# Multi-layer network with sparse attention, gated linear attention, mLSTM and MLPs

A Trainium2 kernel in Tile, and a series of changes to it. Each change is traced through the code, then its result is given.

The kernel keeps 512 tokens of width 1024 in SBUF and runs several mixing layers, each followed by a feed-forward block. The large projections work on operands split into a high and a low F32R part: ScalarE writes the high part, VectorE or GpSimd the remainder, and TensorE accumulates high·high, high·low and low·high in PSUM. In the feed-forward blocks `proj_seven` forms a 2-by-2 block product from seven block products, using sums of inputs from `x_sums` and sums of weights from `w_sums`. PSUM is shared as eight banks under the tags `a`, `t`, `s` and `o` with 3, 2, 2 and 1 slots. Tile derives all semaphores from the recorded reads and writes, and gives a slot to its next tile only after every access to the earlier one.

## The inputs

The reference program's inputs, by name, type and shape:

~~~text
x: float32 [1, 512, 1024]
positions: int32 [1, 512]
a_w_in: float32 [1, 1024, 2120]
a_w_o: float32 [1, 1024, 1024]
b_w_in: float32 [1, 1024, 3088]
b_w_a2: float32 [1, 16, 512]
b_b_a: float32 [1, 512]
b_g_norm: float32 [1, 256]
b_w_o: float32 [1, 1024, 1024]
ln_mix_g: float32 [2, 1024]
ln_mix_b: float32 [2, 1024]
mlp_w_up: float32 [2, 1024, 4096]
mlp_w_down: float32 [2, 4096, 1024]
ln_mlp_g: float32 [2, 1024]
ln_mlp_b: float32 [2, 1024]
c_2: float32 [1, 1024]
w_ada_2: float32 [1, 1024, 6144]
b_ada_2: float32 [1, 6144]
norm_mix_g_2: float32 [1, 1024]
w_in_2: float32 [1, 1024, 2832]
q_norm_g_2: float32 [1, 64]
k_norm_g_2: float32 [1, 64]
conv_w_2: float32 [1, 5, 1024]
conv_b_2: float32 [1, 1024]
gate_b_2: float32 [1, 16]
mlstm_norm_g_2: float32 [1, 512]
w_out_2: float32 [1, 1024, 1024]
norm_ffn_g_2: float32 [1, 1024]
w_gate_2: float32 [1, 1024, 2816]
w_up_2: float32 [1, 1024, 2816]
w_down_2: float32 [1, 2816, 1024]
final_norm_g_2: float32 [1024]
~~~

## The kernel

This version passes the check below. Parts that the changes do not touch are left out, as marked.

~~~python
from contextlib import ExitStack, contextmanager
import numpy as np
import concourse.bass as bass
import concourse.tile as tile
from concourse import mybir
from concourse.masks import make_identity
from concourse._compat import with_exitstack
F32 = mybir.dt.float32
F32R = mybir.dt.float32r
I32 = mybir.dt.int32
AF = mybir.ActivationFunctionType
ALU = mybir.AluOpType
AX = mybir.AxisListType
PSUM = bass.MemoryType.PSUM
ORDER_A = "S2 V S3 V S1 Q0 B1 Q0 A00 A10 Q1 A11 B2 A20 A01 B3 Q1 A30 X A21 O O O A31 O".split()
ORDER_2 = [x.split() for x in ("VM VM AQ AQ KV W KV C",
                               "A1 A3 A2 C A0 C C OG",
                               "OG G M00 M01 F N00 N01 M10 F M11 N10 F N11 M20 M21 F N20 N21 F M30 N30 M31 F N31 F F")]
P = 128
S = 512
NT = S // P
D = 1024
KB = D // P
ALPHA = 4.0 ** 0.25
NEG = -1.0e30
TAKEN = -3.0e38
TWO_PI = 2.0 * np.pi
class Net:
    def __init__(self, ctx, tc, ins, out):
        self.tc, self.nc, self.ins, self.out = tc, tc.nc, ins, out
        nc = self.nc
        self.cp = ctx.enter_context(tc.tile_pool(name="cp", bufs=1))
        self.wp = ctx.enter_context(tc.tile_pool(name="wp", bufs=2))
        self.sp = ctx.enter_context(tc.tile_pool(name="sp", bufs=4))
        self.pp = ctx.enter_context(tc.tile_pool(name="pp", bufs=2, space=PSUM))
        self.new_xt()
        self.xh = self.cp.tile([P, KB, S], F32R, name="xT_hi")
        self.xl = self.cp.tile([P, KB, S], F32R, name="xT_lo")
        self.ident = self.cp.tile([P, P], F32, name="ident")
        make_identity(nc, self.ident)
        self.identr = self.cp.tile([P, P], F32R, name="identr")
# ... lines 42 to 44 left out
        self.share = True
    def new_xt(self):
        self.xt = self.cp.tile([P, NT, D], F32, tag="xt", name="x_tok")
    @contextmanager
    def urgent(self):
        was = self.tc.cur_priority
        self.tc.cur_priority = start = -1000000 + self.nurgent
        yield
        self.nurgent += self.tc.cur_priority - start
        self.tc.cur_priority = was
    def const(self, val):
        if val not in self.epst:
            t = self.cp.tile([P, 1], F32, name=f"c{len(self.epst)}")
            self.nc.vector.memset(t, float(val))
            self.epst[val] = t
        return self.epst[val]
    def mm(self, ps, lt, rt, first, last):
        self.nc.tensor.matmul(ps, lt, rt, start=first, stop=last)
    def mm3(self, ps, lh, ll, rh, rl, first, last):
        self.mm(ps, lh, rh, first, False)
        self.mm(ps, lh, rl, False, False)
        self.mm(ps, ll, rh, False, last)
    def lo(self, out, x, hi, eng=None):
        (eng or self.nc.vector).tensor_tensor(out, x, hi.bitcast(F32), op=ALU.subtract)
    def hi(self, out, x):
        self.nc.scalar.activation(out, x, AF.Copy)
    def split(self, hi, lo, x):
        self.hi(hi, x)
        self.lo(lo, x, hi)
    def bank(self, tag="t", dt=F32):
        return self.pp.tile([P, 512], dt, tag=tag, bufs={"a": 3, "t": 2, "s": 2, "o": 1}[tag], name="ps_" + tag)
    def wraw(self, srcs, kb, n, name="w"):
        with self.urgent():
            raw = self.wp.tile([P, 2048], F32, tag="raw", name=name + "r")[:, : kb * n]
            rv = raw.rearrange("p (k n) -> p k n", k=kb)
            for psl, ap in srcs:
                self.nc.sync.dma_start(rv[psl], ap)
        return raw, rv
    def wsplit(self, raw, kb, n, name="w", pieces=2):
        with self.urgent():
            wh = self.wp.tile([P, 2048], F32R, tag="wh", name=name + "h")[:, : kb * n]
            wl = self.wp.tile([P, 2048], F32R, tag="wl", name=name + "l")[:, : kb * n]
            step = -(-kb // pieces)
            for i, k0 in enumerate(range(0, kb, step)):
                sl = slice(k0 * n, min(kb, k0 + step) * n)
                self.hi(wh[:, sl], raw[:, sl])
                self.lo(wl[:, sl], raw[:, sl], wh[:, sl], self.nc.gpsimd if i % 2 and self.share else self.nc.vector)
        return (wh.rearrange("p (k n) -> p k n", k=kb), wl.rearrange("p (k n) -> p k n", k=kb))
    def wchunk(self, w, r0, kb, c0, n):
        return self.wcols(w, r0, kb, [(c0, n)])
    def wcols(self, w, r0, kb, cols):
        n = sum(m for _, m in cols)
        with self.urgent():
            raw = self.wp.tile([P, 2048], F32, tag="raw", name="wr")[:, : kb * n]
            rv = raw.rearrange("p (k n) -> p k n", k=kb)
            o = 0
            for c0, m in cols:
                self.nc.sync.dma_start(rv[:, :, o : o + m], w[r0 : r0 + kb * P, c0 : c0 + m].rearrange("(k p) n -> p k n", p=P))
                o += m
        return self.wsplit(raw, kb, n)
    def wchunk4(self, w, r0, c0):
        return self.wchunk(w, r0, 4, c0, 512)
    def wheads(self, w, r0, c0):
        raw, _ = self.wraw([(slice(64 * b, 64 * b + 64), w[r0 + b * 256 : r0 + b * 256 + 256, c0 : c0 + 512]
                             .rearrange("(r d) n -> d r n", d=64)) for b in range(2)], 4, 512)
        return self.wsplit(raw, 4, 512)
    def proj_tok(self, *args, **kw):
        for _ in self.proj_steps(*args, **kw):
            pass
    def proj_steps(self, ah, al, chunks, n, evac, tiles=range(NT), serial=False, tags="a"):
# ... lines 115 to 117 left out
        for t0 in ([[t] for t in tiles] if serial else [tiles] if nck == 1 else [tiles[i : i + 2] for i in range(0, len(tiles), 2)]):
            ps = {}
            for ci in range(nck):
                if ci not in got:
                    got[ci] = chunks[ci]()
                wh, wl, ks = got[ci]
                for t in t0:
                    if ci == 0:
                        ps[t] = self.bank(tags[t % len(tags)])
                    ts = slice(t * P, (t + 1) * P)
                    prods = [(x(k)[:, ts], wh[:, j, :]) for j, k in enumerate(ks) for x in (ah, al)]
                    prods += [(ah(k)[:, ts], wl[:, j, :]) for j, k in enumerate(ks)]
                    for i, (x, y) in enumerate(prods):
                        self.mm(ps[t][:, :n], x, y, ci == 0 and i == 0, ci == nck - 1 and i == len(prods) - 1)
                    if ci == nck - 1:
                        evac(t, ps[t][:, :n])
            yield
    def xk(self):
        return lambda k: self.xh[:, k, :], lambda k: self.xl[:, k, :]
    def wtok(self, w, *cols, r0=0):
        def mk(i):
            return lambda: (*self.wcols(w, r0 + i * 512, 4, cols), list(range(4 * i, 4 * i + 4)))
        return [mk(i) for i in range(2)]
    def proj_feat(self, w, c0, nblk, evac):
        for b0 in range(0, nblk, 2):
            self.proj_pairs([(w, c0 + b0 * P, lambda b, ps: evac(b0 + b, ps))])
    def proj_pairs(self, pairs):
        xh, xl = self.xh, self.xl
        work = []
        for i, (w, c0, evac) in enumerate(pairs):
            wh, wl = self.wchunk(w, 0, KB, c0, 2 * P)
            work += [(wh, wl, b, self.bank("aaao"[2 * i + b] if len(pairs) == 2 else "a"), evac) for b in range(2)]
        parts = [slice(0, S // 2), slice(S // 2, S)] if len(pairs) == 2 else [slice(0, S)]
        for part in parts:
            for wh, wl, b, ps, evac in work:
                sl = slice(b * P, (b + 1) * P)
                for k in range(KB):
                    self.mm3(ps[:, part], wh[:, k, sl], wl[:, k, sl], xh[:, k, part], xl[:, k, part], k == 0, k == KB - 1)
                if part is parts[-1]:
                    evac(b, ps)
    def x_sums(self, pool):
        nc = self.nc
        th = pool.tile([P, 4, 4, S // 2], F32R, tag="th", name="th")
        tl = pool.tile([P, 4, 4, S // 2], F32R, tag="tl", name="tl")
        q = lambda x, k, t: x[:, 4 * k : 4 * k + 4, t * (S // 2) : (t + 1) * (S // 2)].bitcast(F32)
        h, l = lambda k, t: q(self.xh, k, t), lambda k, t: q(self.xl, k, t)
        tt = nc.vector.tensor_tensor
        tmp = pool.tile([P, 4, S // 2], F32, name="eu")
        f3, f1 = (pool.tile([P, 4, S // 2], F32, tag="eo", name="xsum", bufs=2) for _ in range(2))
        for f, a, b in ((f3, (1, 1), (0, 1)), (f1, (0, 0), (0, 1))):
            tt(f, h(*a), h(*b), op=ALU.subtract)
            tt(tmp, l(*a), l(*b), op=ALU.subtract)
            tt(f, f, tmp, op=ALU.add)
        self.split(th[:, 0], tl[:, 0], f1)
        self.split(th[:, 2], tl[:, 2], f3)
        tt(f3, f3, h(0, 0), op=ALU.add)
        tt(f3, f3, l(0, 0), op=ALU.add)
        nc.scalar.activation(th[:, 1], f3, AF.Copy, scale=-1.0)
        nc.vector.scalar_tensor_tensor(tl[:, 1], f3, -1.0, th[:, 1].bitcast(F32), op0=ALU.mult, op1=ALU.subtract)
        tt(f3, f3, h(1, 0), op=ALU.subtract)
        tt(f3, f3, l(1, 0), op=ALU.subtract)
        self.split(th[:, 3], tl[:, 3], f3)
        return th, tl
    def w_sums(self, pool, w, c0):
        nc = self.nc
        raw, _ = self.wraw([(slice(None), w[:, c0 : c0 + 2 * P].rearrange("(k p) n -> p k n", p=P))], KB, 2 * P)
        v = raw.rearrange("p (h k f n) -> p h k f n", h=2, k=4, f=2)
        with self.urgent():
            wh = self.wp.tile([P, 2048], F32R, tag="wh", name="wh")
            wl = self.wp.tile([P, 2048], F32R, tag="wl", name="wl")
            sh = [pool.tile([P, 4, 2, P], F32R, tag="wsh", name="wsh", bufs=3) for _ in range(2)]
            sl = [pool.tile([P, 4, 2, P], F32R, tag="wsl", name="wsl", bufs=3) for _ in range(2)]
            tt = nc.vector.tensor_tensor
            q4 = lambda x: x.rearrange("p (k n) -> p k n", k=4)
            a11, a21, a12, a22 = v[:, 0, :, 0], v[:, 0, :, 1], v[:, 1, :, 0], v[:, 1, :, 1]
            self.hi(q4(wh[:, 0:512]), a11)
            self.hi(wh[:, 512:1536], raw[:, 1024:2048])
            self.lo(q4(wl[:, 0:512]), a11, q4(wh[:, 0:512]))
            self.lo(wl[:, 512:1536], raw[:, 1024:2048], wh[:, 512:1536])
            tt(a22, a22, a21, op=ALU.add)
            tt(a21, a21, a11, op=ALU.add)
            tt(a11, a11, a22, op=ALU.add)
            tt(a12, a12, a11, op=ALU.add)
            for i in range(2):
                self.hi(sh[i], v[:, i])
                self.lo(sl[i], v[:, i], sh[i])
        b = [x[:, 512:1536].rearrange("p (k f n) -> p k f n", k=4, f=2) for x in (wh, wl)]
        a = [q4(x[:, 0:512]) for x in (wh, wl)]
        part = lambda i, f: (sh[i][:, :, f], sl[i][:, :, f])
        return {"A11": a, "A12": [x[:, :, 0] for x in b], "A22": [x[:, :, 1] for x in b],
                "S2": part(0, 0), "S3": part(0, 1), "S4": part(1, 0), "S1": part(1, 1)}
    def proj_seven(self, pool, w, c0, xs, first):
        nc = self.nc
        ws = self.w_sums(pool, w, c0)
        th, tl = xs
        H = S // 2
        raw = lambda k, t: [x[:, 4 * k : 4 * k + 4, t * H : (t + 1) * H] for x in (self.xh, self.xl)]
        ts = lambda i: [x[:, i] for x in (th, tl)]
        b0, b1, b2 = (self.bank("a") for _ in range(3))
        prods = [("A11", raw(0, 0), b0[:, :H]), ("S1", ts(0), b1[:, :H]), ("S3", ts(2), b1[:, H:]), ("A12", raw(1, 0), b0[:, H:]),
                 ("S2", ts(1), b0[:, :H]), ("S4", raw(1, 1), b2[:, :H]), ("A22", ts(3), b2[:, H:])]
        eo = pool.tile([P, 4, H], F32, tag="eo", name="eo", bufs=2)
        eu = pool.tile([P, 4, H], F32, name="eu")
        two = lambda b: b.rearrange("p (a n) -> p a n", a=2)
        tt = nc.vector.tensor_tensor
        for name, (xh, xl), ps in prods:
            wh, wl = ws[name]
            for k in range(4):
                self.mm(ps, wh[:, k], xh[:, k], k == 0, False)
                self.mm(ps, wh[:, k], xl[:, k], False, False)
            for k in range(4):
                self.mm(ps, wl[:, k], xh[:, k], False, k == 3)
            if name == "A11":
                nc.scalar.activation(eo[:, 3], ps, AF.Copy)
            elif name == "S2":
                tt(eu[:, 0:2], eo[:, 3:4].to_broadcast([P, 2, H]), two(b0), op=ALU.add)
                nc.scalar.activation(eo[:, 0], eu[:, 1], first)
                tt(eu[:, 2:4], eu[:, 0:1].to_broadcast([P, 2, H]), two(b1), op=ALU.add)
                tt(eo[:, 3], eu[:, 3], b1[:, :H], op=ALU.add)
        tt(eo[:, 1:3], eu[:, 2:4], two(b2), op=ALU.add)
        return eo
    def transpose_half(self, src, oh, ol, t, half):
        ps = self.bank()
        for j in range(4):
            self.nc.tensor.transpose(ps[:, j * P : (j + 1) * P], src[:, j * P : (j + 1) * P], self.ident)
        pv = ps.rearrange("p (k n) -> p k n", k=4)
        sl = (slice(None), slice(4 * half, 4 * half + 4), slice(t * P, (t + 1) * P))
        self.split(oh[sl], ol[sl], pv)
    def bcast_row(self, dst, row):
        self.nc.sync.dma_start(dst, row.unsqueeze(0).to_broadcast([P, row.shape[0]]))
    def ln_stats(self, src, st, h):
        self.nc.vector.bn_stats(st[:, h, :], src[:, h * 512 : (h + 1) * 512])
    def ln_tile(self, src, st, t, g, b, parts=True):
        nc, sp = self.nc, self.sp
        mv = sp.tile([P, 2], F32, name="mv")
        nc.vector.bn_aggr(mv, st)
        sd = sp.tile([P, 1], F32, name="sd")
        nc.scalar.activation(sd, mv[:, 1:2], AF.Sqrt, bias=self.const(1e-5), scale=1.0)
        rs = sp.tile([P, 1], F32, name="rs")
        nc.vector.reciprocal(rs, sd)
        for h in range(2):
            sl = slice(h * 512, (h + 1) * 512)
            x = self.xt[:, t, sl]
            nc.vector.scalar_tensor_tensor(x, src[:, sl], mv[:, 0:1], g[:, sl], op0=ALU.subtract, op1=ALU.mult)
            nc.vector.scalar_tensor_tensor(x, x, rs, b[:, sl], op0=ALU.mult, op1=ALU.add)
            if parts:
                self.transpose_half(x, self.xh, self.xl, t, h)
def rotary_tables(net, pool, positions, inv):
    nc = net.nc
    pi = pool.tile([NT, P], I32, name="pos_i")
    nc.scalar.dma_start(pi, positions[0].rearrange("(t p) -> t p", p=P))
    pr = pool.tile([NT, P], F32, name="pos_r")
    nc.vector.tensor_copy(pr, pi)
    pt = net.bank("s")
    nc.tensor.transpose(pt[:, :NT], pr, net.ident[:NT, :NT])
    pf = pool.tile([P, NT], F32, name="pos_f")
    nc.vector.tensor_copy(pf, pt[:, :NT])
    iv = pool.tile([P, 8], F32, name="inv")
    net.bcast_row(iv, inv)
    ang = pool.tile([P, NT, 8], F32, name="ang")
    nc.vector.tensor_tensor(ang, pf.unsqueeze(2).to_broadcast([P, NT, 8]),
                            iv.unsqueeze(1).to_broadcast([P, NT, 8]), op=ALU.mult)
    cc = pool.tile([P, NT, 16], F32, name="cc")
    ss = pool.tile([P, NT, 16], F32, name="ss")
# ... lines 282 to 286 left out
    for shift, dst, sgn in ((0.0, "s", 1.0), (0.25, "c", 1.0)):
        n = pool.tile([P, NT, 8], F32, name="n_" + dst)
# ... lines 289 to 291 left out
        r = pool.tile([P, NT, 8], F32, name="r_" + dst)
# ... lines 293 to 305 left out
def rotate(net, pool, src, H, t, cc, ss, eng):
    a = pool.tile([P, 8, 16], F32, name="rot_a")[:, :H, :]
    b = pool.tile([P, 8, 16], F32, name="rot_b")[:, :H, :]
    eng.tensor_tensor(a, src[:, :, 0:16], cc[:, t, :].unsqueeze(1).to_broadcast([P, H, 16]), op=ALU.mult)
    eng.tensor_tensor(b[:, :, 0:8], src[:, :, 8:16], ss[:, t, 0:8].unsqueeze(1).to_broadcast([P, H, 8]), op=ALU.mult)
    eng.tensor_tensor(b[:, :, 8:16], src[:, :, 0:8], ss[:, t, 8:16].unsqueeze(1).to_broadcast([P, H, 8]), op=ALU.mult)
    eng.tensor_tensor(a, a, b, op=ALU.add)
    return a
def split_rot(net, pool, src, rot, hi, lo, scale=None):
    nc = net.nc
    for sl, x in ((slice(16, 64), src[:, :, 16:64]), (slice(0, 16), rot)):
        if scale is None:
            net.split(hi[:, :, sl], lo[:, :, sl], x)
        else:
            nc.scalar.activation(hi[:, :, sl], x, AF.Copy, scale=scale)
            nc.vector.scalar_tensor_tensor(lo[:, :, sl], x, scale, hi[:, :, sl].bitcast(F32), op0=ALU.mult, op1=ALU.subtract)
def transpose_stack(net, st, n, dst_of):
    nc = net.nc
    for j0 in range(0, n, 4):
        m = min(4, n - j0)
        ps = net.bank("t", F32R)
        for j in range(m):
            nc.tensor.transpose(ps[:, j * P : (j + 1) * P], st[:, j0 + j, :], net.identr)
        v = ps[:, : m * P].bitcast(F32).rearrange("p (j n) -> p j n", j=m)
        nc.scalar.activation(dst_of(j0, m), v, AF.Copy)
def softmax_pv(net, pool, t, W, nkb, qT, kTh, kTl, v, g0, bias, oh, ol, kofs, pw=512, norm="addd", copy="dddd"):
# ... lines 332 to 335 left out
    for gi in range(2):
        pt = pool.tile([P, NT, 4, P], F32, name="pt", bufs=2)
        for r in range(4):
# ... lines 339 to 342 left out
            mn = pool.tile([P, 1], F32, name="mn", bufs=4)
            pr = pool.tile([P, pw], F32, tag="prob", name="prob", bufs=4)[:, :W]
# ... lines 345 to 350 left out
            sm = pool.tile([P, 1], F32, name="sum", bufs=4)
            nc.scalar.activation(pr, src, AF.Exp, bias=mn, scale=-1.0, accum_out=sm)
            rc = pool.tile([P, 1], F32, name="rcp", bufs=4)
# ... lines 354 to 371 left out
def layer_a(net, first):
# ... lines 373 to 375 left out
    with tc.tile_pool(name="da", bufs=1) as da:
        caus = da.tile([P, P], F32, name="caus")
# ... lines 378 to 380 left out
        kTh = da.tile([P, 4, S], F32R, name="kTh")
        kTl = da.tile([P, 4, S], F32R, name="kTl")
        v = da.tile([P, NT, 4, 64], F32, name="v")
        qT = [net.cp.tile([P, 8, S], F32R, tag="xt", name="qT0"), da.tile([P, 8, S], F32R, name="qT1")]
        with tc.tile_pool(name="di", bufs=1) as di, tc.tile_pool(name="dr", bufs=2) as dr:
            cc, ss = rotary_tables(net, di, I["positions"], I["inv_a"])
            iq = da.tile([P, 8 * S], F32R, tag="iq", name="iq")
            iqT = iq[:, : 24 * P].rearrange("p (h n) -> p h n", h=8)
            ik = iq[:, 24 * P :].rearrange("p (a n) -> p a n", a=2)
            iws = di.tile([P, NT, 8], F32, name="iws")
            def ev_heads(dst, tofs, h0, scale, pool=False):
                def f(t, ps):
                    if pool:
                        raw = dr.tile([P, 512], F32, name="qraw", bufs=1)
                        nc.scalar.activation(raw, ps, AF.Copy)
                        ps = raw
                    v8 = ps.rearrange("p (h d) -> p h d", h=8)
                    rot = rotate(net, dr, v8, 8, t, cc, ss, nc.gpsimd if pool else nc.vector)
                    st = dr.tile([P, 10, 2, 64], F32R, tag="st", name="hst")[:, :8]
                    split_rot(net, dr, v8, rot, st[:, :, 0, :], st[:, :, 1, :], scale)
                    sv = st.rearrange("p h a d -> p h (a d)")
                    transpose_stack(net, sv, 8, lambda j0, m: dst[:, h0 + j0 : h0 + j0 + m, (t - tofs) * P : (t - tofs + 1) * P])
                return f
            net.proj_tok(*xk, [lambda: (*first, [0, 1, 2, 3]), net.wtok(w_in, (1536, 512))[1]], 512, ev_heads(iqT, 1, 0, None), tiles=range(1, NT))
            def ev_k(t, ps):
# ... lines 406 to 408 left out
                st = dr.tile([P, 2, 5, 2, 64], F32R, tag="st", name="kst")
# ... lines 410 to 419 left out
            def score(t):
                W = (t + 1) * P
                sc = scs[t] = di.tile([P, S], F32, name=f"sc{t}")[:, :W]
                for h in range(8):
# ... lines 424 to 427 left out
                    rl = di.tile([P, 576], F32, tag="prob", name="rl", bufs=4)[:, :W]
# ... lines 429 to 434 left out
            def best(t):
                sc = scs[t]
                for rnd in range(16):
                    m8 = dr.tile([P, 8], F32, name=f"m8_{t}")
                    nc.vector.max(m8, sc)
                    nc.vector.match_replace(sc, m8, sc, TAKEN)
                nc.vector.tensor_scalar(sc, sc, TAKEN, -NEG, op0=ALU.not_equal, op1=ALU.mult)
                bias[t] = sc
            def attend(t, gp):
                if gp == 0 and "oa" not in have:
                    have["oa"] = da.tile([P, 2, 4, S], F32R, tag="iq", name="oa")
                oh, ol = (have["oa"][:, 0], have["oa"][:, 1]) if gp == 0 else (net.xh, net.xl)
                softmax_pv(net, di, t, (t + 1) * P, t + 1, qT[gp], kTh, kTl, v, 2 * gp, bias[t], oh, ol, 4 * gp, 576, "dada", "aaaa")
            def reload():
                net.new_xt()
                for t in range(NT):
                    nc.sync.dma_start(net.xt[:, t, :], I["x"][0, t * P : (t + 1) * P, :])
# ... lines 452 to 467 left out
def load_ln(net, pool, g, b):
    gt = pool.tile([P, D], F32, name="ln_g")
    bt = pool.tile([P, D], F32, name="ln_b")
    net.bcast_row(gt, g)
    net.bcast_row(bt, b)
    return gt, bt
def out_part(net, w_o, ah, al):
    def ev(t, ps):
        net.nc.vector.scalar_tensor_tensor(net.xt[:, t, 0:512], net.xt[:, t, 0:512], ALPHA, ps, op0=ALU.mult, op1=ALU.add)
    return net.proj_steps(ah, al, [lambda: (*net.wheads(w_o, 0, 0), list(range(4)))], 512, ev, serial=True)
def out_ln(net, i, w_o, oa=None):
    nc, tc, I = net.nc, net.tc, net.ins
    with tc.tile_pool(name="ol", bufs=1) as op:
        g, b = load_ln(net, op, I["ln_mix_g"][i], I["ln_mix_b"][i])
        acc = op.tile([P, NT, D], F32, name="acc")
        st = op.tile([P, NT, 2, 6], F32, name="st")
        for c in range(2):
            def mk(gp):
                chunk = net.wchunk4 if oa is None else net.wheads
                return lambda: (*chunk(w_o, gp * 512, c * 512), list(range(4 * gp, 4 * gp + 4)))
            def ev(t, ps):
                sl = slice(c * 512, (c + 1) * 512)
                nc.vector.scalar_tensor_tensor(acc[:, t, sl], net.xt[:, t, sl], 1.0 if oa is not None and c == 0 else ALPHA, ps, op0=ALU.mult, op1=ALU.add)
                net.ln_stats(acc[:, t, :], st[:, t], c)
                if c == 1:
                    net.ln_tile(acc[:, t, :], st[:, t], t, g, b)
# ... lines 494 to 497 left out
def down_half(net, w, g, n, hid, evac, serial=False):
    h = lambda i: lambda k: hid[2 * g + k // 2][i][:, k % 2, :]
    kb = 2 * len(hid[2 * g : 2 * g + 2])
    net.proj_tok(h(0), h(1), [lambda: (*net.wchunk(w, g * 512, kb, n * 512, 512), list(range(kb)))], 512,
                 lambda t, ps: evac(g, n, t, ps), serial=True, tags="st")
def down_last(net, pool, w, g, hid, evac):
    hs = hid[2 * g :]
    kb = 2 * len(hs)
    w0 = net.wchunk(w, g * 512, kb, 0, 512)
    raw, _ = net.wraw([(slice(None), w[g * 512 : g * 512 + kb * P, 512:1024].rearrange("(k p) n -> p k n", p=P))], kb, 512)
    w1 = []
    with net.urgent():
        for i in range(kb // 2):
            h, l = (pool.tile([P, 2, 512], F32R, tag=x, name=x, bufs=3) for x in ("wsh", "wsl"))
            net.split(h, l, raw[:, i * 1024 : (i + 1) * 1024].rearrange("p (k n) -> p k n", k=2))
            w1.append((h, l))
    for t in range(NT):
        ts = slice(t * P, (t + 1) * P)
        for n in range(2):
            ps = net.bank("sa"[n])
            part = lambda i, k: (w0[i][:, k] if n == 0 else w1[k // 2][i][:, k % 2])
            for k in range(kb):
                for i in range(2):
                    net.mm(ps, hs[k // 2][i][:, k % 2, ts], part(0, k), k == 0 and i == 0, False)
            for k in range(kb):
                net.mm(ps, hs[k // 2][0][:, k % 2, ts], part(1, k), False, k == kb - 1)
            evac(g, n, t, ps)
def mlp(net, i, extra, mod=None):
    nc, tc, I = net.nc, net.tc, net.ins
    w_up, w_dn = I["mlp_w_up"][i], I["mlp_w_down"][i]
    net.share = False
    with tc.tile_pool(name="ml", bufs=1) as mp:
        st = mp.tile([P, NT, 2, 6], F32, name="st")
        hid, rows = [], []
        NG = 8
        def hidden():
            hid.append([mp.tile([P, 2, S], F32R, tag=x, name=x, bufs=3) for x in ("hh", "hl")])
            return hid[-1]
        def ev_up(j, ps):
            hh, hl = hidden() if j % 2 == 0 else hid[-1]
            r = mp.tile([P, S], F32, tag="eo", name="relu", bufs=2)
            nc.scalar.activation(r, ps, AF.Relu)
            nc.vector.tensor_tensor(r, r, r, op=ALU.mult)
            net.split(hh[:, j % 2, :], hl[:, j % 2, :], r)
        def up(c):
            e = net.proj_seven(mp, w_up, c * 256, xs, AF.Relu)
            hh, hl = hidden()
            for v, sc in ((e[:, 1], 1.0), (e[:, 2:4], -1.0)):
                nc.scalar.activation(v, v, AF.Relu, scale=sc)
            nc.scalar.activation(e, e, AF.Square)
            v = e.rearrange("p (f t) n -> p f (t n)", f=2)
            net.split(hh, hl, v)
        def ev_dn(g, n, t, ps):
            sl = slice(n * 512, (n + 1) * 512)
# ... lines 552 to 556 left out
            if g == NG - 1:
                net.ln_stats(net.xt[:, t, :], st[:, t], n)
                if n == 1:
                    net.ln_tile(net.xt[:, t, :], st[:, t], t, rows[0][:, 0], rows[0][:, 1], mod is None)
                    if mod is not None:
                        rms_mod(net, mp, t, rows[0][:, 2], rows[0][:, 3], hm=rows[1][:, t], jtag="eo")
        net.proj_pairs([(w_up, 2 * i * P, lambda b, ps, i=i: ev_up(2 * i + b, ps)) for i in range(2)])
        xs = net.x_sums(mp)
# ... lines 565 to 573 left out
        rows += [mp.tile([P, NT, D], F32, tag=tag, name="rows_" + tag) for tag in ("th", "tl")]
        for n, r in enumerate([I["ln_mlp_g"][i], I["ln_mlp_b"][i]] + [net.mod[m] for m in mod or ()]):
            net.bcast_row(rows[0][:, n], r)
        down_last(net, mp, w_dn, NG - 1, hid, ev_dn)
    net.share = True
def layer_b(net):
    nc, tc, I = net.nc, net.tc, net.ins
    w_in, w_o = I["b_w_in"][0], I["b_w_o"][0]
    xh, xl = net.xh, net.xl
    H, DV, C = 4, 256, P
    NCH = S // C
    with tc.tile_pool(name="gb", bufs=1) as gb, tc.tile_pool(name="gt", bufs=2) as gt:
        eye = gb.tile([P, P], I32, name="eye")
        nc.sync.dma_start(eye, I["eye"])
        masks = gb.tile([P, 7, C // 2], I32, name="masks")
        nc.sync.dma_start(masks, I["lvl"])
        b = gb.tile([P, H, S], F32, name="bcum")
        attn = gb.tile([P, H, S], F32, name="attnT")
        nc.gpsimd.memset(attn, 0.0)
        ones = gb.tile([P, C], F32, name="ones")
        nc.gpsimd.memset(ones, 1.0)
        gn = gb.tile([P, DV], F32, name="gn")
        net.bcast_row(gn, I["b_g_norm"][0])
        qT = gb.tile([P, H, S], F32, name="gqT")
        kT = gb.tile([P, H, S], F32, name="gkT")
        def ev_q(j, ps):
            nc.scalar.activation(qT[:, j, :], ps, AF.Copy, scale=float(np.float32(128.0 ** -0.5)))
        def ev_k(j, ps):
            nc.scalar.activation(kT[:, j, :], ps, AF.Copy)
        with net.urgent():
            wn = gb.tile([P, KB, 16], F32, name="wn")
            nc.gpsimd.dma_start(wn, w_in[:, 3072:3088].rearrange("(k p) n -> p k n", p=P))
            wnr = gb.tile([P, KB, 32], F32R, name="wnr")
# ... lines 607 to 609 left out
        wa = gt.tile([P, S], F32, tag="d", name="wa", bufs=3)
# ... lines 611 to 613 left out
        al = gt.tile([P, S], F32, tag="x", name="al")
# ... lines 615 to 620 left out
        y = gb.tile([P, NT, D], F32, name="gy")
# ... lines 622 to 636 left out
        for h in range(H):
            ps = net.bank("s")
            kq = gt.tile([P, S], F32, tag="x", name="kq")
# ... lines 640 to 644 left out
            for lv in range(7):
# ... lines 646 to 650 left out
                d = gt.tile([P, S], F32, tag="d", name="d", bufs=3)
                x = gt.tile([P, S], F32, tag="x", name="x")
# ... lines 653 to 667 left out
        v = gb.tile([P, NT, D], F32, name="gv")
        ssq = gb.tile([P, NT, H], F32, name="ssq")
# ... lines 670 to 672 left out
        st = [gb.tile([P, DV], F32, name=f"state{h}") for h in range(H)]
        def chunk(c):
            sl = slice(c * C, (c + 1) * C)
            if c > 0:
                qe = gt.tile([P, H, C], F32, tag="qe", name="qe")
                nc.scalar.activation(qe, b[:, :, sl], AF.Exp, scale=1.0 / 16.0)
                el = gt.tile([P, H], F32, name="el")
                nc.vector.tensor_copy(el, qe[:, :, C - 1])
                nc.vector.tensor_tensor(qe, qe, qT[:, :, sl], op=ALU.mult)
            if c < NCH - 1:
                kd = gt.tile([P, H, C], F32, tag="x", name="kd")
# ... lines 684 to 690 left out
                kdt = gt.tile([P, H, P], F32, name="kdt", bufs=1)
                nc.scalar.activation(kdt, pt.rearrange("p (h n) -> p h n", h=H), AF.Copy)
            for hp in range(2):
# ... lines 694 to 703 left out
                sq = gt.tile([P, 512], F32, tag="sq", name="sq", bufs=1)
# ... lines 705 to 718 left out
        def gate(c, t, ps):
            sl = slice(c * 512, (c + 1) * 512)
            r = gt.tile([P, 512], F32, tag="r", name="r", bufs=3)
# ... lines 722 to 738 left out
def ada(net):
# ... lines 740 to 742 left out
    def piece(cg, pool):
        if have.get("pool") is not pool:
            have["pool"] = pool
            cd = have["cd"] = pool.tile([P, KB], F32, name="cond")
            nc.sync.dma_start(cd, I["c_2"][0].rearrange("(k p) -> p k", p=P))
            nc.scalar.activation(cd, cd, AF.Silu)
            ones = have["ones"] = pool.tile([P, 32], F32, name="ones1")
            nc.vector.memset(ones, 1.0)
        cd, ones = have["cd"], have["ones"]
        acc = pool.tile([P, D], F32, name="mod_acc")
        for k in range(KB):
            raw = pool.tile([P, D], F32, name="mod_raw", bufs=2)
# ... lines 755 to 759 left out
        def quarters(src):
            dst = pool.tile([P, 256], F32, name="mod_b", bufs=2)
            for n in range(4):
                nc.sync.dma_start(dst[32 * n : 32 * n + 32, :], src[:, n * 256 : (n + 1) * 256].to_broadcast([32, 256]))
            return dst
        row = pool.tile([P, 256], F32, name="mod_row")
# ... lines 766 to 776 left out
def load_mod(net, pool, a, b):
    at = pool.tile([P, D], F32, name="mod_a")
    bt = pool.tile([P, D], F32, name="mod_s")
    net.bcast_row(at, net.mod[a])
    net.bcast_row(bt, net.mod[b])
    return at, bt
def rms_half(net, pool, sq, x, h, tag="junk"):
    junk = pool.tile([P, 512], F32, tag=tag, name="junk", bufs=2)
    net.nc.scalar.activation(junk, x[:, h * 512 : (h + 1) * 512], AF.Square, accum_out=sq[:, h : h + 1])
def rms_rstd(net, sq):
    nc, sp = net.nc, net.sp
    sd = sp.tile([P, 1], F32, name="sd")
    nc.vector.tensor_tensor(sd, sq[:, 0:1], sq[:, 1:2], op=ALU.add)
    nc.scalar.activation(sd, sd, AF.Sqrt, bias=net.const(1e-6), scale=1.0 / D)
    rs = sp.tile([P, 1], F32, name="rs")
    nc.vector.reciprocal(rs, sd)
    return rs
def rms_mod(net, pool, t, a, b, sq=None, hm=None, jtag="junk"):
    nc = net.nc
    if sq is None:
        sq = net.sp.tile([P, 2], F32, name="sq2")
# ... lines 798 to 800 left out
    if hm is None:
        hm = pool.tile([P, D], F32, name="hm", bufs=1)
# ... lines 803 to 807 left out
def head_rms(net, pool, x, H, d, name, tag="hsq", bufs=2):
    nc = net.nc
    sq = pool.tile([P, 512], F32, tag=tag, name="hsq", bufs=bufs)[:, : H * d]
    nc.scalar.activation(sq, x, AF.Square)
    ss = pool.tile([P, H], F32, name="hss" + name)
    nc.vector.tensor_reduce(ss, sq.rearrange("p (h d) -> p h d", h=H), axis=AX.X, op=ALU.add)
    nc.scalar.activation(ss, ss, AF.Sqrt, bias=net.const(1e-6), scale=1.0 / d)
    nc.vector.reciprocal(ss, ss)
    return ss
def run_steps(order, flows, acts):
    for step in order:
        if step in flows:
            next(flows[step])
        else:
            acts[step[0]](*map(int, step[1:]))
def second(net):
# ... lines 824 to 826 left out
    H = 4
    xk = net.xk()
    with tc.tile_pool(name="sm", bufs=1) as sm:
        qk = sm.tile([P, 8, S], F32, name="mqk")
        v1 = sm.tile([P, NT, H, P + 2], F32, name="mv")
        nc.gpsimd.memset(v1[:, :, :, P : P + 2], 1.0)
        og = sm.tile([P, NT, H * P], F32, name="mog")
        gates = sm.tile([P, NT, 16], F32, name="gtok")
        oah = sm.tile([P, 4, S], F32R, name="oah")
        oal = sm.tile([P, 4, S], F32R, name="oal")
        cw = sm.tile([P, 48], F32, name="cw")
        with tc.tile_pool(name="sa", bufs=1) as sa:
            qT = sa.tile([P, 8, S], F32R, name="aqT")
            kTh = sa.tile([P, 2, S], F32R, name="akTh")
            kTl = sa.tile([P, 2, S], F32R, name="akTl")
            v = sa.tile([P, NT, 2, 64], F32, name="av")
            def ev_conv(j, ps):
                y = qk[:, j, :]
                nc.scalar.activation(y, ps, AF.Identity, bias=cw[:, 40 + j : 41 + j], scale=cw[:, 16 + j : 17 + j])
                for k in (0, 1, 3, 4):
                    sh = k - 2
                    o = slice(max(0, -sh), S - max(0, sh))
                    i = slice(max(0, sh), S - max(0, -sh))
                    nc.vector.scalar_tensor_tensor(y[:, o], ps[:, i], cw[:, k * 8 + j : k * 8 + j + 1], y[:, o],
                                                   op0=ALU.mult, op1=ALU.add)
            def conv():
                for j in (0, 4, 2, 6):
                    net.proj_feat(w_in, 768 + j * P, 2, lambda b, ps: ev_conv(j + b, ps))
                    yield
            def conv_weights():
                pc = net.bank("t")
                nc.tensor.transpose(pc[:, :48], cw48, net.ident[:48, :48])
                nc.vector.tensor_copy(cw, pc[:, :48])
            flows = {"C": conv(), "OG": net.proj_steps(*xk, net.wtok(w_in, (2304, 512)), 512,
                                                        lambda t, ps: nc.scalar.activation(og[:, t, :], ps, AF.Copy))}
            with tc.tile_pool(name="sr", bufs=2) as sr:
                flows["VM"] = net.proj_steps(*xk, net.wtok(w_in, (1792, 512)), 512, lambda t, ps: nc.scalar.activation(
                    v1[:, t, :, 0:P], ps.rearrange("p (h d) -> p h d", h=H), AF.Copy))
                cw48 = sr.tile([48, P], F32, name="cw48", bufs=1)
# ... lines 866 to 869 left out
                gb = sr.tile([P, 16], F32, name="gate_b", bufs=1)
                net.bcast_row(gb, I["gate_b_2"][0])
                def rope(x, Hn, t, cg, sg):
# ... lines 873 to 875 left out
                    xn = v3(sr.tile([P, 512], F32, tag="xn", name="xn"))
                    bb = v3(sr.tile([P, 512], F32, tag="xb", name="xb", bufs=1))
# ... lines 878 to 887 left out
                def ev_q(t, ps):
                    xn = rope(ps, 8, t, tabs["cq"], tabs["sq"])
                    st = sr.tile([P, 8, 2, 64], F32R, tag="st", name="qst", bufs=1)
                    nc.scalar.activation(st[:, :, 0, :], xn, AF.Copy, scale=-0.125)
                    nc.vector.scalar_tensor_tensor(st[:, :, 1, :], xn, -0.125, st[:, :, 0, :].bitcast(F32), op0=ALU.mult, op1=ALU.subtract)
                    transpose_stack(net, st.rearrange("p h a d -> p h (a d)"), 8,
                                    lambda j0, m: qT[:, j0 : j0 + m, t * P : (t + 1) * P])
                flows["AQ"] = net.proj_steps(*xk, net.wtok(w_in, (0, 512)), 512, ev_q)
                def ev_kv(t, ps):
                    xn = rope(ps[:, 0:128], 2, t, tabs["ck"], tabs["sk"])
                    st = sr.tile([P, 2, 2, 2, 64], F32R, tag="st", name="kst", bufs=1)
# ... lines 899 to 910 left out
            with tc.tile_pool(name="sp2", bufs=1) as sp2:
                run_steps(ORDER_2[1], flows, {"A": lambda t: softmax_pv(net, sp2, t, S, NT, qT, kTh, kTl, v, 0, None, oah, oal, 0)})
        with tc.tile_pool(name="mo", bufs=1) as mo:
            g1 = mo.tile([P, D], F32, name="g1")
# ... lines 915 to 918 left out
            with tc.tile_pool(name="mo2", bufs=1) as mo2:
                mix_out(net, mo2, w_out, g1, a, b, oah, oal)
    ffn(net)
def axial_tables(net, pool):
    nc, I = net.nc, net.ins
    c = pool.tile([P, NT, 64], F32, name="axc", bufs=1)
    s = pool.tile([P, NT, 64], F32, name="axs", bufs=1)
# ... lines 926 to 928 left out
    for n, g in (("q", I["q_norm_g_2"]), ("k", I["k_norm_g_2"])):
        gt = pool.tile([P, 64], F32, name="g_" + n, bufs=1)
        net.bcast_row(gt, g[0])
        gs = pool.tile([P, 2, 2, 16], F32, name="gs_" + n, bufs=1)
# ... lines 933 to 935 left out
        for nm, tab, gg in (("c", c, gt), ("s", s, gs.rearrange("p a b d -> p (a b d)"))):
            o = pool.tile([P, NT, 64], F32, name="tab" + nm + n, bufs=1)
# ... lines 938 to 940 left out
def mlstm_prep(net, mb, gates):
    nc, tc, I = net.nc, net.tc, net.ins
    H = 4
    cm = mb.tile([P, 2, P], F32, name="cm")
    nc.sync.dma_start(cm, I["cmask"])
    em = mb.tile([P, 2, NT, H], F32, name="em")
    bd = mb.tile([P, 2, NT, H], F32, name="bd")
    bo = mb.tile([P, 2, NT, NT, H], F32, name="bo")
    rh = mb.tile([36, S], F32R, name="rowh")
    rl = mb.tile([36, S], F32R, name="rowl")
    with tc.tile_pool(name="mp", bufs=1) as mp:
        tri = mp.tile([P, 3, P], F32, name="tri")
        nc.sync.dma_start(tri, I["tri"])
        gv = gates.rearrange("p t (a b) -> p t a b", a=4)
        lf = mp.tile([P, NT, 2, H], F32, name="lf")
        li = mp.tile([P, NT, 2, H], F32, name="li")
        ab = mp.tile([P, NT, 2, H], F32, name="lab")
# ... lines 958 to 964 left out
        pft = mp.tile([P, 2, NT, H], F32, name="pft")
        ones = mp.tile([H, P], F32, name="ones4")
        nc.vector.memset(ones, 1.0)
        r = mp.tile([36, S], F32, name="rowr")
        nc.gpsimd.memset(r, 0.0)
        for d in range(2):
            rows = []
            for nm, src in (("f", lf), ("i", li)):
# ... lines 973 to 975 left out
                x = mp.tile([H, S], F32, tag=f"row{nm}", name=f"row{nm}{d}")
# ... lines 977 to 980 left out
            m = mp.tile([H, S], F32, tag="rowm", name=f"rowm{d}")
            nc.vector.tensor_tensor_scan(rv(m), rv(f), rv(i), 0.0, op0=ALU.add, op1=ALU.max)
            pf = mp.tile([H, S], F32, tag="rowp", name=f"rowp{d}")
# ... lines 984 to 999 left out
        sums = mp.tile([P, 3, NT, 2, H], F32, name="sums")
# ... lines 1001 to 1014 left out
def mlstm(net, qk, v1, og, prep, flows):
    nc, tc, I = net.nc, net.tc, net.ins
    H = 4
    cm, em, bd, bo, rh, rl = prep
    with tc.tile_pool(name="mb", bufs=1) as mb, tc.tile_pool(name="mt", bufs=2) as mt:
        for j in range(8):
            nc.scalar.activation(qk[:, j, :], qk[:, j, :], AF.Silu)
        gt = mb.tile([P, H * P], F32, name="mng")
        net.bcast_row(gt, I["mlstm_norm_g_2"][0])
        def gate():
            for t in range(NT):
                nc.scalar.activation(og[:, t, :], og[:, t, :], AF.Sigmoid)
                nc.gpsimd.tensor_tensor(og[:, t, :], og[:, t, :], gt, op=ALU.mult)
        hacc = mb.tile([P, NT, H, P], F32, name="hacc")
        ssq = mb.tile([P, NT, H], F32, name="ssq")
        ksc = float(np.float32(128.0 ** -0.5))
        have = {}
        def head(h, d):
            if d == 0:
                ss = have[h] = []
                for a in range(NT):
                    ps = net.bank("s")
                    nc.tensor.matmul(ps, qk[:, 4 + h, a * P : (a + 1) * P], qk[:, h, :], start=True, stop=True)
                    s = mt.tile([P, S], F32, name="ssb", bufs=4)
# ... lines 1039 to 1045 left out
            rm = mt.tile([P, NT, P], F32, name="rm")
# ... lines 1047 to 1049 left out
            for a in range(NT):
                bs = list(range(a, NT)) if d == 0 else list(range(0, a + 1))
                w = mt.tile([P, S], F32, name="wexp", bufs=8)
# ... lines 1053 to 1061 left out
        def value(h, d):
            ws = have[h, d]
            acc = [net.bank("a") for _ in range(2)]
            den = mt.tile([P, NT], F32, name="den")
# ... lines 1066 to 1083 left out
            sq = mt.tile([P, NT, P], F32, tag="rm", name="hsq")
# ... lines 1085 to 1094 left out
def mix_part(net, mo, w_out, g1, oah, oal):
    nc = net.nc
    for c in range(2):
        def ev(t, ps):
            sl = slice(c * 512, (c + 1) * 512)
            tmp = mo.tile([P, 512], F32, name="mtmp", bufs=2)
            nc.vector.tensor_tensor(tmp, ps, g1[:, sl], op=ALU.mult)
            nc.gpsimd.tensor_tensor(net.xt[:, t, sl], net.xt[:, t, sl], tmp, op=ALU.add)
        yield from net.proj_steps(lambda k: oah[:, k, :], lambda k: oal[:, k, :],
                                  [lambda: (*net.wheads(w_out, 0, c * 512), list(range(4)))], 512, ev, serial=True)
def mix_out(net, mo, w_out, g1, a, b, oah, oal):
    nc = net.nc
    sq = mo.tile([P, NT, 2], F32, name="msq")
    def ev(c, t, ps):
        sl = slice(c * 512, (c + 1) * 512)
        tmp = mo.tile([P, 512], F32, name="mtmp", bufs=2)
        nc.vector.tensor_tensor(tmp, ps, g1[:, sl], op=ALU.mult)
        nc.vector.tensor_tensor(net.xt[:, t, sl], net.xt[:, t, sl], tmp, op=ALU.add)
        rms_half(net, mo, sq[:, t, :], net.xt[:, t, :], c)
        if c == 1:
            rms_mod(net, mo, t, a, b, sq[:, t, :])
# ... lines 1116 to 1120 left out
def ffn(net):
    nc, tc, I = net.nc, net.tc, net.ins
    wg, wu, wd = I["w_gate_2"][0], I["w_up_2"][0], I["w_down_2"][0]
    with tc.tile_pool(name="ff", bufs=1) as fp:
        acc = fp.tile([P, NT, D], F32, name="acc")
        sq = fp.tile([P, NT, 2], F32, name="fsq")
        hid, rows = [], []
        net.share = False
        NCH = 11
        NG = 6
        def hidden():
            hid.append([fp.tile([P, 2, S], F32R, tag=x, name=x, bufs=3) for x in ("hh", "hl")])
            return hid[-1]
        gate = []
        def ev_g(j, ps):
            if j == 0:
                gate.append(fp.tile([P, 2, S], F32, tag="eo", name="silu", bufs=2))
            nc.scalar.activation(gate[-1][:, j, :], ps, AF.Silu)
        def ev_u(j, ps):
            hh, hl = hidden() if j == 0 else hid[-1]
            s = gate[-1][:, j, :]
            nc.vector.tensor_tensor(s, s, ps, op=ALU.mult)
            net.split(hh[:, j, :], hl[:, j, :], s)
        def up(c):
            sg = net.proj_seven(fp, wg, c * 256, xs, AF.Silu)
            for v, sc in ((sg[:, 1], 1.0), (sg[:, 2:4], -1.0)):
                nc.scalar.activation(v, v, AF.Silu, scale=sc)
            e = net.proj_seven(fp, wu, c * 256, xs, AF.Copy)
            hh, hl = hidden()
            nc.vector.tensor_tensor(e[:, 0:2], e[:, 0:2], sg[:, 0:2], op=ALU.mult)
            nc.vector.scalar_tensor_tensor(e[:, 2:4], e[:, 2:4], -1.0, sg[:, 2:4], op0=ALU.mult, op1=ALU.mult)
            net.split(hh, hl, e.rearrange("p (f t) n -> p f (t n)", f=2))
        def ev_dn(g, n, t, ps):
# ... lines 1154 to 1164 left out
            junk = fp.tile([P, 512], F32, tag="eo", name="junk", bufs=2)
# ... lines 1166 to 1186 left out
        for tag, row in (("th", net.mod[5]), ("tl", I["final_norm_g_2"])):
            rows.append(fp.tile([P, D], F32, tag=tag, name="row_" + tag))
            net.bcast_row(rows[-1], row)
        down_last(net, fp, wd, NG - 1, hid, ev_dn)
def load_x(net, src, w=None):
# ... lines 1192 to 1194 left out
    with net.urgent():
        if w is not None:
            raw = net.wp.tile([P, 2048], F32, tag="raw", name="wr")
# ... lines 1198 to 1210 left out
def store_x(net, dst):
    for t in range(NT):
        net.nc.sync.dma_start(dst[t * P : (t + 1) * P, :], net.xt[:, t, :])
# ... lines 1214 to 1239 left out
STAGES = ["ln1", "mlp1", "ln2", "mlp2", "out"]
@with_exitstack
def tile_net(ctx: ExitStack, tc: tile.TileContext, ins, out, first=0, last=4):
    net = Net(ctx, tc, ins, out)
    dp = ctx.enter_context(tc.tile_pool(name="dr_mod", bufs=1, space=bass.MemoryType.DRAM))
    net.mod = dp.tile([6, D], F32, name="mod")
    fw = load_x(net, ins["x"][0], ins["a_w_in"][0][0:512, 1536:2048] if first == 0 else None)
    if first == 4:
        with tc.tile_pool(name="ada", bufs=1) as ap:
# ... lines 1249 to 1267 left out
_INS = ['x', 'positions', 'a_w_in', 'a_w_o', 'b_w_in', 'b_w_a2', 'b_b_a', 'b_g_norm', 'b_w_o', 'ln_mix_g', 'ln_mix_b',
# ... lines 1269 to 1271 left out
def kernel(**inputs):
# ... lines 1273 to 1278 left out
    for name, a in data.items():
        arrays[f"in_{name}_dram"] = a
        args[name] = nc.dram_tensor(f"in_{name}_dram", a.shape, mybir.dt.from_np(a.dtype), kind="ExternalInput").ap()
    out = nc.dram_tensor("out_0_dram", (1, S, D), F32, kind="ExternalOutput").ap()
# ... lines 1283 to 1287 left out
~~~

## The check

Each version is built for the chip and then run in the instruction-level simulator with its race detector on. The run must end, and the outputs must be finite and agree with the reference within bounds. A version can fail by a data race (a PSUM bank conflict among them), a semaphore race, a deadlock, NaN or inf, wrong values, a read of memory that it has not written, or a refusal by the build. The simulator fills memory that was never written with NaN and refuses most reads of bytes that still belong to an earlier tile. Tile gives a tile its slot at its first write; tiles of one tag take their slots in the order in which the code first writes them, while other ready work may be reordered; a deadlock over slots is found when the kernel is built.

## Change 1, to the kernel above

~~~diff
--- before.py
+++ after.py
@@ -537,7 +537,7 @@
             hh, hl = hidden() if j % 2 == 0 else hid[-1]
             r = mp.tile([P, S], F32, tag="eo", name="relu", bufs=2)
             nc.scalar.activation(r, ps, AF.Relu)
-            nc.vector.tensor_tensor(r, r, r, op=ALU.mult)
+            nc.scalar.activation(r, r, AF.Square)
             net.split(hh[:, j % 2, :], hl[:, j % 2, :], r)
         def up(c):
             e = net.proj_seven(mp, w_up, c * 256, xs, AF.Relu)
~~~

In `ev_up`, the in-place squaring of `r` after the Relu moves from a VectorE `tensor_tensor` multiply to a ScalarE `activation` with `AF.Square`. Two things are to be checked: whether the in-place Square leaves in `r` the same square of the Relu output within the bounds, and whether `net.split` reads `r` only after that write and before its `eo` slot is reused.

`nc.scalar.activation(r, ps, AF.Relu)` writes all 512 columns of `r`. `nc.scalar.activation(r, r, AF.Square)` then reads and writes the same 512 columns, each element at its own address, with no scale or bias passed. Tile records the second as a read after the first's write. The Trainium skill's page "ScalarE: Activation LUTs" lists both relu and square at a budget of 1 ULP. So `r` holds the squared Relu output to within fp32 rounding, far inside the bounds.

`net.split` is traced after the Square. Its `hi` reads `r` on ScalarE, and its `lo` reads `r` and the high part on VectorE, so both carry a read-after-write edge to the Square, the VectorE one across engines. `ev_up` runs for `j` = 0 to 3 while the tag `eo` has `bufs=2`. The third `r` therefore takes a slot that an earlier `r` has left, and its first write, a Relu, waits for a release that depends on every access to that `r`, `lo` included. No slot changes hands before its last read.

Verdict: it passes the check.

Result: the version passed the check.

## Change 2, on top of change 1

~~~diff
--- before.py
+++ after.py
@@ -42,7 +42,6 @@
         nc.vector.tensor_copy(self.identr, self.ident)
         self.epst = {}
         self.nurgent = 0
-        self.share = True
     def new_xt(self):
         self.xt = self.cp.tile([P, NT, D], F32, tag="xt", name="x_tok")
     @contextmanager
@@ -88,7 +87,7 @@
             for i, k0 in enumerate(range(0, kb, step)):
                 sl = slice(k0 * n, min(kb, k0 + step) * n)
                 self.hi(wh[:, sl], raw[:, sl])
-                self.lo(wl[:, sl], raw[:, sl], wh[:, sl], self.nc.gpsimd if i % 2 and self.share else self.nc.vector)
+                self.lo(wl[:, sl], raw[:, sl], wh[:, sl], self.nc.gpsimd if i % 2 else self.nc.vector)
         return (wh.rearrange("p (k n) -> p k n", k=kb), wl.rearrange("p (k n) -> p k n", k=kb))
     def wchunk(self, w, r0, kb, c0, n):
         return self.wcols(w, r0, kb, [(c0, n)])
@@ -162,20 +161,22 @@
         q = lambda x, k, t: x[:, 4 * k : 4 * k + 4, t * (S // 2) : (t + 1) * (S // 2)].bitcast(F32)
         h, l = lambda k, t: q(self.xh, k, t), lambda k, t: q(self.xl, k, t)
         tt = nc.vector.tensor_tensor
+        f3, f1 = (pool.tile([P, 4, S // 2], F32, tag="eo", name="xsum", bufs=2) for _ in range(2))
         tmp = pool.tile([P, 4, S // 2], F32, name="eu")
-        f3, f1 = (pool.tile([P, 4, S // 2], F32, tag="eo", name="xsum", bufs=2) for _ in range(2))
-        for f, a, b in ((f3, (1, 1), (0, 1)), (f1, (0, 0), (0, 1))):
-            tt(f, h(*a), h(*b), op=ALU.subtract)
-            tt(tmp, l(*a), l(*b), op=ALU.subtract)
-            tt(f, f, tmp, op=ALU.add)
-        self.split(th[:, 0], tl[:, 0], f1)
+        def whole(f, k, t):
+            tt(f, h(k, t), l(k, t), op=ALU.add)
+        whole(tmp, 0, 1)
+        whole(f3, 1, 1)
+        tt(f3, f3, tmp, op=ALU.subtract)
         self.split(th[:, 2], tl[:, 2], f3)
-        tt(f3, f3, h(0, 0), op=ALU.add)
-        tt(f3, f3, l(0, 0), op=ALU.add)
+        whole(f1, 0, 0)
+        tt(tmp, f1, tmp, op=ALU.subtract)
+        self.split(th[:, 0], tl[:, 0], tmp)
+        tt(f3, f3, f1, op=ALU.add)
         nc.scalar.activation(th[:, 1], f3, AF.Copy, scale=-1.0)
         nc.vector.scalar_tensor_tensor(tl[:, 1], f3, -1.0, th[:, 1].bitcast(F32), op0=ALU.mult, op1=ALU.subtract)
-        tt(f3, f3, h(1, 0), op=ALU.subtract)
-        tt(f3, f3, l(1, 0), op=ALU.subtract)
+        whole(f1, 1, 0)
+        tt(f3, f3, f1, op=ALU.subtract)
         self.split(th[:, 3], tl[:, 3], f3)
         return th, tl
     def w_sums(self, pool, w, c0):
@@ -213,9 +214,9 @@
         H = S // 2
         raw = lambda k, t: [x[:, 4 * k : 4 * k + 4, t * H : (t + 1) * H] for x in (self.xh, self.xl)]
         ts = lambda i: [x[:, i] for x in (th, tl)]
-        b0, b1, b2 = (self.bank("a") for _ in range(3))
-        prods = [("A11", raw(0, 0), b0[:, :H]), ("S1", ts(0), b1[:, :H]), ("S3", ts(2), b1[:, H:]), ("A12", raw(1, 0), b0[:, H:]),
-                 ("S2", ts(1), b0[:, :H]), ("S4", raw(1, 1), b2[:, :H]), ("A22", ts(3), b2[:, H:])]
+        b0, b1, b2, b3 = (self.bank(x) for x in "oaaa")
+        prods = [("A11", raw(0, 0), b0[:, :H]), ("S1", ts(0), b1[:, :H]), ("S3", ts(2), b1[:, H:]), ("A12", raw(1, 0), b2[:, H:]),
+                 ("S2", ts(1), b2[:, :H]), ("S4", raw(1, 1), b3[:, :H]), ("A22", ts(3), b3[:, H:])]
         eo = pool.tile([P, 4, H], F32, tag="eo", name="eo", bufs=2)
         eu = pool.tile([P, 4, H], F32, name="eu")
         two = lambda b: b.rearrange("p (a n) -> p a n", a=2)
@@ -230,11 +231,11 @@
             if name == "A11":
                 nc.scalar.activation(eo[:, 3], ps, AF.Copy)
             elif name == "S2":
-                tt(eu[:, 0:2], eo[:, 3:4].to_broadcast([P, 2, H]), two(b0), op=ALU.add)
+                tt(eu[:, 0:2], eo[:, 3:4].to_broadcast([P, 2, H]), two(b2), op=ALU.add)
                 nc.scalar.activation(eo[:, 0], eu[:, 1], first)
                 tt(eu[:, 2:4], eu[:, 0:1].to_broadcast([P, 2, H]), two(b1), op=ALU.add)
                 tt(eo[:, 3], eu[:, 3], b1[:, :H], op=ALU.add)
-        tt(eo[:, 1:3], eu[:, 2:4], two(b2), op=ALU.add)
+        tt(eo[:, 1:3], eu[:, 2:4], two(b3), op=ALU.add)
         return eo
     def transpose_half(self, src, oh, ol, t, half):
         ps = self.bank()
~~~

It drops `self.share`, so odd `wsplit` pieces always go to GpSimd, rewrites `x_sums` around `whole`, and spreads `proj_seven` over four banks, one tagged `o`. Two things are to be checked: whether each bank read in `proj_seven` holds the products its sum needs, with its slot free when first written, and whether `tmp`, `f1` and `f3` hold the intended block sums at each `split`.

A11 goes to `b0[:, :H]` and is copied to `eo[:, 3]`. S1 and S3 fill the halves of `b1`, S2 and A12 those of `b2`, S4 and A22 those of `b3`. So `two(b2)` gives A11+S2 in `eu[:, 0]` and A11+A12 in `eu[:, 1]`, `two(b1)` adds S1 and S3, and `two(b3)` adds S4 and A22. A12 has stopped before S2 starts in the same bank, and by the Trainium skill's page "PSUM — Partial Sum Buffer" a start clears written bits, not data. One `o` tile and three `a` tiles meet one and three slots, and each call's bank readers are traced before the next call's first writes, so every slot comes free.

In `x_sums`, write xkt for block (k, t). `tmp` takes x01 and `f3` becomes x11−x01, split to index 2. `f1` takes x00 and `tmp` becomes x00−x01, split to index 0. `f3` plus `f1` gives the negated index 1. `f1` is refilled with x10 and subtracted for index 3. Each overwrite follows the reads of the old value, and Tile orders it behind them.

Verdict: it passes the check.

Result: the version passed the check.

## Change 3, to the kernel above

~~~diff
--- before.py
+++ after.py
@@ -228,13 +228,14 @@
             for k in range(4):
                 self.mm(ps, wl[:, k], xh[:, k], False, k == 3)
             if name == "A11":
-                nc.scalar.activation(eo[:, 3], ps, AF.Copy)
+                nc.scalar.activation(eu[:, 3], ps, AF.Copy)
+            elif name == "A12":
+                nc.scalar.activation(eo[:, 0], ps, first)
             elif name == "S2":
-                tt(eu[:, 0:2], eo[:, 3:4].to_broadcast([P, 2, H]), two(b0), op=ALU.add)
-                nc.scalar.activation(eo[:, 0], eu[:, 1], first)
-                tt(eu[:, 2:4], eu[:, 0:1].to_broadcast([P, 2, H]), two(b1), op=ALU.add)
-                tt(eo[:, 3], eu[:, 3], b1[:, :H], op=ALU.add)
-        tt(eo[:, 1:3], eu[:, 2:4], two(b2), op=ALU.add)
+                tt(eu[:, 0], eu[:, 3], ps, op=ALU.add)
+                tt(eu[:, 1:3], eu[:, 0:1].to_broadcast([P, 2, H]), two(b1), op=ALU.add)
+                tt(eo[:, 3], eu[:, 2], b1[:, :H], op=ALU.add)
+        tt(eo[:, 1:3], eu[:, 1:3], two(b2), op=ALU.add)
         return eo
     def transpose_half(self, src, oh, ol, t, half):
         ps = self.bank()
~~~

In `proj_seven` the A11 copy goes to `eu[:, 3]`, `eo[:, 0]` is activated from the A12 product's `ps`, and the later sums use shifted `eu` slices. Two things are to be checked: whether `eu[:, 0]` and `eu[:, 1:3]` hold the sums their readers expect when read, and whether `eo[:, 0]` receives `first` of the complete sum for its output block.

After A11, `eu[:, 3]` holds A11. In the S2 branch `ps` is `b0[:, :H]`, now S2, so `eu[:, 0]` becomes A11+S2. `eu[:, 1:3]` then adds the halves of `b1`, S1 and S3, to that, and `eo[:, 3]` takes `eu[:, 2]` plus S1. The last line adds `two(b2)`, S4 and A22, to `eu[:, 1:3]`. No slice is overwritten before its reader, so these sums are what their readers expect.

Within `proj_seven`, `eo[:, 0]` is written once, by `nc.scalar.activation(eo[:, 0], ps, first)` in the A12 branch. There `ps` is `b0[:, H:]`, and the A12 group opens with start at `k == 0`, so it holds A12·x(1,0) alone. A11·x(0,0) lies in `eu[:, 3]`, which is read only for `eu[:, 0]` and the sums built on it, never for `eo[:, 0]`. The first output block is a contraction over all eight k blocks, A11 for the first four and A12 for the last four. `first` is applied to half of it, and the other half is never added, for Relu, Silu and Copy alike. One quarter of every `proj_seven` result is wrong, and the error passes into the output.

Verdict: it gives wrong values.

Result: the version gave wrong values.

~~~text
output 0 (1, 512, 1024): relative error 8.685e-01 (under 2e-2 is asked for); farthest at (0, 26, 24): 182.18333435058594 for -137.7036590576172
~~~

## Change 4, on top of change 2

~~~diff
--- before.py
+++ after.py
@@ -42,6 +42,7 @@
         nc.vector.tensor_copy(self.identr, self.ident)
         self.epst = {}
         self.nurgent = 0
+        self.share = True
     def new_xt(self):
         self.xt = self.cp.tile([P, NT, D], F32, tag="xt", name="x_tok")
     @contextmanager
@@ -87,7 +88,7 @@
             for i, k0 in enumerate(range(0, kb, step)):
                 sl = slice(k0 * n, min(kb, k0 + step) * n)
                 self.hi(wh[:, sl], raw[:, sl])
-                self.lo(wl[:, sl], raw[:, sl], wh[:, sl], self.nc.gpsimd if i % 2 else self.nc.vector)
+                self.lo(wl[:, sl], raw[:, sl], wh[:, sl], self.nc.gpsimd if i % 2 and self.share else self.nc.vector)
         return (wh.rearrange("p (k n) -> p k n", k=kb), wl.rearrange("p (k n) -> p k n", k=kb))
     def wchunk(self, w, r0, kb, c0, n):
         return self.wcols(w, r0, kb, [(c0, n)])
~~~

It restores `self.share = True` in `Net.__init__` and makes `wsplit` choose GpSimd for odd pieces only while `self.share` is true. Two things are to be checked: whether `self.share` is set before every `wsplit` that reads it, and whether `wl` is complete and correctly ordered after `wh` and `raw` on whichever engine runs `lo`.

`Net.__init__` sets `self.share = True` right after `self.nurgent = 0`. `tile_net` runs `net = Net(ctx, tc, ins, out)` before `load_x` and every layer, and the constructor itself calls no `wsplit`. `mlp` later sets the attribute to False and back to True, and `ffn` sets it to False. These are plain Python statements executed while the kernel is traced, so every `wsplit` finds a defined boolean.

With the default `pieces=2`, `step` is 2 for `kb` 4 and `n` 512; for `kb` 8 and `n` 256 it is 4. Both give the slices 0:1024 and 1024:2048, which cover the 2048 columns once. For each slice `hi` writes `wh` on ScalarE, and `lo` then reads `raw` and `wh` and writes `wl`. All three tiles are in SBUF, which VectorE and GpSimd both read and write, and both run the same subtract. Tile records the reads of the DMA's `raw` and of ScalarE's `wh`, and the matmuls' reads of `wl`, whichever engine is chosen. So `wl` is complete before TensorE uses it.

Verdict: it passes the check.

Result: the version passed the check.

## Change 5, on top of change 2

~~~diff
--- before.py
+++ after.py
@@ -42,6 +42,7 @@
         nc.vector.tensor_copy(self.identr, self.ident)
         self.epst = {}
         self.nurgent = 0
+        self.share = True
     def new_xt(self):
         self.xt = self.cp.tile([P, NT, D], F32, tag="xt", name="x_tok")
     @contextmanager
@@ -87,7 +88,7 @@
             for i, k0 in enumerate(range(0, kb, step)):
                 sl = slice(k0 * n, min(kb, k0 + step) * n)
                 self.hi(wh[:, sl], raw[:, sl])
-                self.lo(wl[:, sl], raw[:, sl], wh[:, sl], self.nc.gpsimd if i % 2 else self.nc.vector)
+                self.lo(wl[:, sl], raw[:, sl], wh[:, sl], self.nc.gpsimd if i % 2 and self.share else self.nc.vector)
         return (wh.rearrange("p (k n) -> p k n", k=kb), wl.rearrange("p (k n) -> p k n", k=kb))
     def wchunk(self, w, r0, kb, c0, n):
         return self.wcols(w, r0, kb, [(c0, n)])
@@ -231,7 +232,7 @@
             if name == "A11":
                 nc.scalar.activation(eo[:, 3], ps, AF.Copy)
             elif name == "S2":
-                tt(eu[:, 0:2], eo[:, 3:4].to_broadcast([P, 2, H]), two(b2), op=ALU.add)
+                tt(eu[:, 0:2], eo[:, 3:4].to_broadcast([P, 2, H]), two(b0), op=ALU.add)
                 nc.scalar.activation(eo[:, 0], eu[:, 1], first)
                 tt(eu[:, 2:4], eu[:, 0:1].to_broadcast([P, 2, H]), two(b1), op=ALU.add)
                 tt(eo[:, 3], eu[:, 3], b1[:, :H], op=ALU.add)
~~~

It restores the `self.share` condition on GpSimd in `wsplit`, and in `proj_seven` the sum into `eu[:, 0:2]` takes `two(b0)` in place of `two(b2)`. Two things are to be checked: whether `self.share` is defined before each `wsplit` reads it, and whether both halves of the bank read into `eu[:, 0:2]` hold the S2 and A12 products at that point.

`self.share = True` is set in `Net.__init__`, and `tile_net` builds `Net` before any weight is loaded, so each `wsplit` finds the attribute. That place holds.

`b0` is a 512-column bank of tag `o`, and its only entry in `prods` is A11 at `b0[:, :H]`, with `H` 256. S2 and A12 both go to `b2`. In the S2 branch `two(b0)` reads all 512 columns. Tag `o` has one slot, and `mlp` has used it before: `proj_pairs` with two pairs takes its fourth bank from `"aaao"`, and its two parts fill columns 0 to 255 and 256 to 511. When `b0` gets the slot, A11 rewrites only 0 to 255, so columns 256 to 511 still belong to the earlier tile.

The sum into `eu[:, 0:2]` therefore reads bytes that `b0` never wrote, and the simulator refuses it. A second fault lies in the lower half, which holds A11 in place of S2, while nothing reads `b2`. That would only alter values, and the refused read comes before any output is compared.

Verdict: it reads memory that it has not written, or goes out of bounds.

Result: the version read memory that it had not written, or went out of bounds.

~~~text
RuntimeError: Attempt to read data for psum tensor ps_o_3376 (id: 257) accessed memory that's potentially conflicting with
  - ps_o_2920 (line 75, id: 246)
~~~

## Change 6, to the kernel above

~~~diff
--- before.py
+++ after.py
@@ -213,9 +213,9 @@
         H = S // 2
         raw = lambda k, t: [x[:, 4 * k : 4 * k + 4, t * H : (t + 1) * H] for x in (self.xh, self.xl)]
         ts = lambda i: [x[:, i] for x in (th, tl)]
-        b0, b1, b2 = (self.bank("a") for _ in range(3))
-        prods = [("A11", raw(0, 0), b0[:, :H]), ("S1", ts(0), b1[:, :H]), ("S3", ts(2), b1[:, H:]), ("A12", raw(1, 0), b0[:, H:]),
-                 ("S2", ts(1), b0[:, :H]), ("S4", raw(1, 1), b2[:, :H]), ("A22", ts(3), b2[:, H:])]
+        b0, b1, b2, b3 = (self.bank(x) for x in "oaaa")
+        prods = [("A11", raw(0, 0), b0[:, :H]), ("S1", ts(0), b1[:, :H]), ("S3", ts(2), b1[:, H:]), ("A12", raw(1, 0), b2[:, H:]),
+                 ("S2", ts(1), b2[:, :H]), ("S4", raw(1, 1), b3[:, :H]), ("A22", ts(3), b3[:, H:])]
         eo = pool.tile([P, 4, H], F32, tag="eo", name="eo", bufs=2)
         eu = pool.tile([P, 4, H], F32, name="eu")
         two = lambda b: b.rearrange("p (a n) -> p a n", a=2)
~~~

It gives `proj_seven` four banks tagged `oaaa` instead of three tagged `a`, and reassigns the destinations in `prods`, leaving the evacuation lines as they are. Two things are to be checked: whether `two(b0)`, `two(b1)` and `two(b2)` each read the products their sums require, and whether the single `o` slot is free whenever `b0` is first written.

`self.bank(x) for x in "oaaa"` makes `b0` the `o` bank. In `prods` only A11 targets it, at `b0[:, :H]`, which is columns 0 to 255; A12 and S2 now go to the halves of `b2`, S4 and A22 to `b3`. The evacuation still computes `eu[:, 0:2]` from `two(b0)`, all 512 columns. `two(b1)` matches S1 and S3, but `two(b0)` includes 256 columns that no product writes.

Tag `o` has one slot, and Tile hands it to `b0` only after the earlier tile's accesses, so it is free at A11's first write. Free does not mean rewritten. In `mlp`, `proj_pairs` with two pairs takes an `o` bank as its fourth and fills all 512 columns. A11 replaces half of the slot, and columns 256 to 511 remain the earlier tile's bytes. The read of `two(b0)` in the S2 branch touches them and is refused.

The last line has a second fault: `two(b2)` now holds S2 and A12, not S4 and A22. It reads `eu[:, 2:4]`, which descends from the refused sum, so it comes later.

Verdict: it reads memory that it has not written, or goes out of bounds.

Result: the version read memory that it had not written, or went out of bounds.

~~~text
RuntimeError: Attempt to read data for psum tensor ps_o_3378 (id: 257) accessed memory that's potentially conflicting with
  - ps_o_2920 (line 75, id: 246)
~~~
